# Two layers: gated linear attention, mLSTM and convolutional gated feed-forward stages

A Trainium2 kernel in Tile, and a series of changes to it. Each change is traced through the code, then its result is given.

The kernel runs `start`, `gla`, `ffn(0)`, `mlstm` and `ffn(1)` in turn over 256 context and 512 latent columns, keeping the residual in `xl` and `xc`. The fp32 operands of the projections are each split into a high and a low F32R half, and `mm3` sums three TensorE products into one PSUM tile. Projection weights arrive by `nc.sync` DMA in three `stage` slots and are split by ScalarE and VectorE, while `Tail` queues normalisation steps in `late` that are run between later matmuls. PSUM is shared by four `mm`, three `aux` and one `ada` slot of one bank each. Tile derives waits from tile accesses and slot releases, and `behind` adds order on the engine of each instruction it is given.

## The inputs

The reference program's inputs, by name, type and shape:

~~~text
x: float32 [1, 512, 1024]
c: float32 [1, 1024]
ctx: float32 [1, 256, 1024]
c_ctx: float32 [1024]
ada_w: float32 [2, 1024, 6144]
ada_b: float32 [2, 6144]
norm_mix_g: float32 [2, 1024]
norm_ffn_g: float32 [2, 1024]
gla_w_in: float32 [1, 1024, 3104]
gla_w_a2: float32 [1, 2, 16, 512]
gla_b_a2: float32 [1, 2, 512]
gla_norm_g: float32 [1, 1024]
gla_w_out: float32 [1, 1024, 1024]
mlstm_w_in: float32 [1, 1024, 3088]
mlstm_b_gate: float32 [1, 16]
mlstm_conv_w: float32 [1, 3, 1024]
mlstm_conv_b: float32 [1, 1024]
mlstm_norm_g: float32 [1, 1024]
mlstm_w_out: float32 [1, 1024, 1024]
ffn_w_up: float32 [2, 1024, 5632]
ffn_conv_w: float32 [2, 3, 3, 2816]
ffn_conv_b: float32 [2, 2816]
ffn_w_down: float32 [2, 2816, 1024]
final_norm_g: float32 [1024]
~~~

## The kernel

This version passes the check below. Parts that the changes do not touch are left out, as marked.

~~~python
from contextlib import ExitStack, contextmanager
from itertools import islice
import numpy as np
import concourse.bass as bass
from concourse import bacc, mybir
from concourse.bass_utils import run_bass_kernel_spmd
from concourse.masks import make_identity
from concourse.tile import TileContext
F32 = mybir.dt.float32
F32R = mybir.dt.float32r
BF16 = mybir.dt.bfloat16
I32 = mybir.dt.int32
AF = mybir.ActivationFunctionType
ALU = mybir.AluOpType
PSUM = bass.MemoryType.PSUM
P = 128
D = 1024
KT = D // P
SEQ = 512
CTX = 256
TOK = SEQ + CTX
W_GRID = 64
ROWS = SEQ // W_GRID
NH = 4
DK = 128
DV = 256
RANK = 16
TAU = 16.0
D_FF = 2816
FT = D_FF // P
EPS = 1e-6
NPAIR = TOK // P
CPAIR = CTX // P
QSCALE = DK ** -0.5
EXP_LN = "natural_log_exp_and_others"
FILL0 = (1.6, 3.2, 3.2, 1.7)
FILL1 = (1.6, 1.6, 1.6, 0.7)
INS = ['x', 'c', 'ctx', 'c_ctx', 'ada_w', 'ada_b', 'norm_mix_g', 'norm_ffn_g',
# ... lines 39 to 41 left out
class TwoPools:
    def __init__(self, a, b, tags):
        self.a, self.b, self.tags = a, b, tags
    def tile(self, shape, dt, tag, name, bufs=1):
        return (self.a if tag in self.tags else self.b).tile(shape, dt, tag=tag, name=name, bufs=bufs)
class Parts:
    def __init__(self, ctx, lat):
        self.ctx, self.lat = ctx, lat
    def __getitem__(self, at):
        p, k, c = at
        return self.lat[p, k, c.start - CTX:c.stop - CTX] if c.start >= CTX else self.ctx[p, k, c]
class Filler:
    def __init__(self, *gens, side=None, every=1.9):
        self.gens, self.owed = list(gens), 0.0
        self.side, self.every, self.since = side, every, 0.0
# ... lines 57 to 66 left out
    def run(self, amount):
        self.owed += amount
        while self.owed > 0 and self.gens:
            self.step()
    def through(self, gen):
        while gen in self.gens:
            self.step()
        self.owed = min(self.owed, 0.0)
    def drain(self):
        while self.gens:
            self.step()
        for _ in self.side or ():
            pass
def drain(gen):
    for _ in gen:
        pass
class Norm:
    def __init__(self, tail, seg, acc):
        self.tail, self.seg, self.b = tail, seg, tail.b
        self.name = f"{tail.name}{seg}"
        self.n = SEQ if seg == 3 else 256
        self.acc = acc
        self.xs = self.b.x_seg(seg)
        self.ps = None
    def square(self, k):
        nc = self.b.nc
        acc = self.acc[k == KT - 1]
        if k in (0, KT - 1):
            nc.scalar.activation(acc, self.xs[k], AF.Square)
            return
        sq = self.tail.sq[k % 2][:, :self.n]
        nc.scalar.activation(sq, self.xs[k], AF.Square)
        (nc.vector if k > 4 else nc.gpsimd).tensor_tensor(acc, acc, sq, op=ALU.add)
    def stat(self, spread=True):
        b, nc = self.b, self.b.nc
        nt = self.n // P
        at = self.n % 512
        if not self.ps:
            for t in range(nt):
                for i in range(2):
                    self.sums(i, t)
        ps = self.ps[0]
        r = self.r = b.pw.tile([P, 4], F32, tag="nr", name=f"nr_{self.name}", bufs=2)[:, :nt]
        if len(self.ps) == 1:
            b.inv_sqrt(r, ps[:, at:at + nt * P:P], D)
        else:
            for t, p in enumerate(self.ps):
                b.inv_sqrt(r[:, t:t + 1], p[:, t * P:t * P + 1], D)
        if not spread:
            return
        for t in range(nt):
            nc.tensor.matmul(ps[:, t * P:(t + 1) * P], r[:, t:t + 1].to_broadcast([P, P]), b.ident,
                             start=True, stop=True)
        self.rb = ps[:, :self.n]
# ... lines 121 to 126 left out
    def mod(self, k):
        b, nc, seg = self.b, self.b.nc, self.seg
        l, which = self.tail.l, self.tail.which
        s = 1 if seg == 2 else 0
        t = b.nt[k % len(b.nt)][:, :self.n]
        out, by = t, lambda v: v
        if seg == 3 and l == 1:
            out, by = t.rearrange("p (w r) -> p r w", r=ROWS), lambda v: v.rearrange("p (r w) -> p r w", r=ROWS)
        nc.vector.scalar_tensor_tensor(out, by(self.xs[k]), b.A[(l, which)][:, k, s:s + 1], by(self.rb),
                                       op0=ALU.mult, op1=ALU.mult)
        if seg == 2:
            h = [v[:, k, 0:CTX] for v in b.h]
        elif seg == 3:
            h = [v[:, k, CTX:TOK] for v in b.h]
        else:
            h = [v[:, k, CTX + seg * 256:CTX + seg * 256 + 256] for v in b.h]
        B = b.shift(l, which, k, s)
        if k in (1, 3, 5):
            nc.scalar.activation(t, t, AF.Identity, bias=B)
            b.split(h[0], h[1], t, eng=nc.gpsimd)
        else:
            b.last_mod = b.split(h[0], h[1], t, bias=B)
# ... lines 149 to 160 left out
    def store(self):
        b, nc = self.b, self.b.nc
        o = [b.pw.tile([P, D], F32, tag="stage", name=f"fo{self.name}{p}", bufs=3) for p in range(2)]
        for i, ps in enumerate(self.turned):
            p, c = i % 2, slice(i // 2 * 512, i // 2 * 512 + 512)
            if p:
# ... lines 167 to 171 left out
class Tail:
    def __init__(self, b, l, which, segs, nt=None):
        self.b, self.l, self.which = b, l, which
        self.at = {(1, 0): 1, (0, 1): 1, (1, 1): 4}.get((l, which))
        self.name = f"{l}{which}"
        scr = [b.pw.tile([P, 512], F32, tag=tag, name=f"scr_{tag}{i}_{self.name}", bufs=n)
               for tag, n in (("ada_w", 3), ("ada_sum", 2)) for i in range(n)]
        two = [[t[:, 0:256], t[:, 256:512]] for t in scr]
        acc, self.sq = ([two[0], scr[1:3]], scr[3:]) if segs == (2, 3) else (list(zip(*two[:2])), two[2])
        b.nt = self.nt = nt or two[3] + two[4]
        self.norms = [Norm(self, seg, a) for seg, a in zip(segs, acc)]
        if which != "fin" and (l, which) != (1, 1):
            b.new_h(self.name)
        b.late = []
    def after(self, si, m):
        n, end = self.norms[si], m == KT - 1
        prev = self.norms[si - 1] if si else None
        n.square(m)
        if self.which == "fin":
# ... lines 191 to 198 left out
            if end:
                if si:
                    for t in range(2):
                        n.sums(0, t, True)
                n.gain(m)
                if si:
                    for t in range(2):
                        n.sums(1, t, True)
                    self.b.late = [lambda: n.stat(False), n.store]
        else:
            late = self.b.late
            self.b.run_late(min(2, len(late) - KT - 1) if m < self.at else 1 if m == self.at else 2)
            if end:
                self.b.late += [n.stat] + [lambda k=k: n.mod(k) for k in range(KT)]
class Body:
    def __init__(self, tc, a, out, es):
        self.tc, self.nc, self.a, self.out = tc, tc.nc, a, out
        nc = tc.nc
        self.pc = es.enter_context(tc.tile_pool(name="const", bufs=1))
        self.pw = es.enter_context(tc.tile_pool(name="w", bufs=1))
        self.es = es
        self.consts()
    def mm_tile(self, name):
        return self.ps.tile([P, 512], F32, tag="mm", name=name, bufs=4)
    def aux_tile(self, name):
        return self.ps.tile([P, 512], F32, tag="aux", name=name, bufs=3)
    def start_tile(self, name):
        self.turn = (self.turn + 1) % 6
        return self.mm_tile(name) if self.turn < 4 else self.aux_tile(name)
    def consts(self):
        nc, pc = self.nc, self.pc
        self.ident = pc.tile([P, P], F32, tag="ident", name="ident")
        make_identity(nc, self.ident)
        self.ones = pc.tile([P, 32], F32, tag="ones", name="ones")
        nc.vector.memset(self.ones, 1.0)
        self.eps = pc.tile([P, 1], F32, tag="eps", name="eps")
        nc.vector.memset(self.eps, EPS)
        self.junk = pc.tile([P, 1], F32, tag="junk", name="junk")
        self.A = {(0, 1): pc.tile([P, KT, 2], F32, tag="A01", name="A01")}
        self.mgb = pc.tile([64, 2], F32, tag="mgb", name="mgb")
    def split(self, hi, lo, src, bias=None, eng=None):
        nc = self.nc
        if bias is None:
            return (nc.scalar.copy(hi, src),
                    (eng or nc.vector).tensor_tensor(lo, src, hi.bitcast(F32), op=ALU.subtract))
        return (nc.scalar.activation(hi, src, AF.Identity, bias=bias),
                nc.vector.scalar_tensor_tensor(lo, src, bias, hi.bitcast(F32), op0=ALU.add, op1=ALU.subtract))
    @contextmanager
    def behind(self, *ins):
        with ExitStack() as es:
            for i in ins:
                es.enter_context(self.tc.issue_after(i.ins))
            yield
    def load_w(self, src, name, kind="", bufs=3, later=False, more=None, eng=None):
        nc = self.nc
        parts = [x.rearrange("(k p) c -> p k c", p=P) for x in (src, more) if x is not None]
        nk, C = parts[0].shape[1], sum(x.shape[2] for x in parts)
        st = self.w_tile(self.pw, F32, "stage", f"st_{name}", 3, nk, C)
        at = 0
        for x in parts:
            nc.sync.dma_start(st[:, :, at:at + x.shape[2]], x)
            at += x.shape[2]
        if later:
            return lambda: self.split_w(st, name, kind, bufs, eng)
        return self.split_w(st, name, kind, bufs, eng)
    def w_tile(self, pool, dt, tag, name, bufs, nk, C):
        t = pool.tile([P, 1024], dt, tag=tag, name=name, bufs=bufs)
        return t[:, :nk * C].rearrange("p (k c) -> p k c", k=nk)
    def split_w(self, st, name, kind, bufs, eng):
        _, nk, C = st.shape
        pw = self.pd if kind else self.pw
# ... lines 270 to 272 left out
        return hi, lo
    def mm3(self, ps, wl, wr, start, stop):
        nc = self.nc
        nc.tensor.matmul(ps, wl[0], wr[0], start=start, stop=False)
        nc.tensor.matmul(ps, wl[0], wr[1], start=False, stop=False)
        nc.tensor.matmul(ps, wl[1], wr[0], start=False, stop=stop)
    def projT_steps(self, ps, w, h, cols):
        for k in range(KT):
            self.mm3(ps, (w[0][:, k, :], w[1][:, k, :]),
                     (h[0][:, k, cols], h[1][:, k, cols]), k == 0, k == KT - 1)
            yield 3 * (cols.stop - cols.start) / 2400
    def projT(self, *args):
        drain(self.projT_steps(*args))
    def vec_table(self, rows, name, pool=None):
        return self.vec_turn(*self.vec_load(rows, name, pool=pool))
    def vec_load(self, rows, name, dma=None, pool=None):
        nc = self.nc
        n = sum(r.shape[0] for r in rows)
        raw = (pool or self.pw).tile([n, P], F32, tag=f"vraw{name if pool else ''}", name=f"vr_{name}")
# ... lines 292 to 296 left out
    def vec_turn(self, raw, n, name):
# ... lines 298 to 300 left out
        t = self.vt.get(name) or self.pc.tile([P, n], F32, tag=f"vt_{name}", name=f"vt_{name}")
        nc.vector.tensor_copy(t, ps[:, :n])
        return t
    def blocks(self, ap):
        return ap.rearrange("(n p) -> n p", p=P)
# ... lines 306 to 331 left out
    def ffn_vectors(self, l):
# ... lines 333 to 341 left out
        return taps[:9], taps[9]
    def run_late(self, n=9):
        for f in self.late[:max(n, 0)]:
            f()
        self.late = self.late[max(n, 0):]
    def ada_setup(self):
        nc, pc = self.nc, self.pc
        self.sil = pc.tile([P, KT, 32], F32, tag="sil", name="sil")
# ... lines 350 to 353 left out
    def ada_load(self, l, blks, k0, nk, pool):
        w = self.a['ada_w'][l]
        st = pool.tile([P, nk, len(blks) * P], F32, tag="astage", name=f"ast{l}_{blks[0]}_{k0}", bufs=4)
# ... lines 357 to 371 left out
    def ada_tile(self, name):
        return self.ps.tile([P, 512], F32, tag="ada", name=name, bufs=1)
    def ada_loads(self, l, blks, pool):
        return [self.ada_load(l, blks, k0, 4, pool) for k0 in range(0, KT, 4)]
    def ada_piece(self, l, blks, pool, sts):
# ... lines 377 to 382 left out
        ev = pool.tile([P, P], F32, tag="adaev", name=f"aev{l}_{blks[0]}", bufs=1)
# ... lines 384 to 392 left out
    def ada_seq(self, parts):
        nc = self.nc
        steps = [(l, part, half, k) for l, part in parts for half in range(2) for k in range(KT)]
        def load(l, part, half, k):
            st = self.pw.tile([P, 512], F32, tag="ada_w", name=f"ast{l}_{part}{half}{k}", bufs=3)
# ... lines 398 to 402 left out
        for i, (l, part, half, k) in enumerate(steps):
# ... lines 404 to 408 left out
            if k == 0:
                acc = [self.pw.tile([P, 512], F32, tag="ada_sum", name=f"asum{s}_{nm}", bufs=2) for s in range(len(c))]
# ... lines 411 to 423 left out
            ev = self.pw.tile([P, 256], F32, tag="adaev", name=f"aev{nm}", bufs=1)
# ... lines 425 to 440 left out
    def ada_step(self, n=1):
        for _ in range(n):
            next(self.ada, None)
    def make_A(self, l, which, b0, n, ns=2):
        nc = self.nc
        key = (l, which)
        if key not in self.A:
            self.A[key] = self.pc.tile([P, KT, 2], F32, tag=f"A{l}{which}", name=f"A{l}{which}")
        g = (self.nmix if which == 0 else self.nffn)[l]
        at = (8 if which == 0 else 32) + b0
        nc.vector.scalar_tensor_tensor(
            self.A[key][:, b0:b0 + n, :ns], self.mod[l][:, at:at + n, :ns], 1.0,
            g[:, b0:b0 + n].unsqueeze(2).to_broadcast([P, n, ns]), op0=ALU.add, op1=ALU.mult)
    def shift(self, l, which, k, s):
        return self.mod[l][:, (0 if which == 0 else 24) + k, s:s + 1]
    def gate(self, l, which, m, s):
        return self.mod[l][:, (16 if which == 0 else 40) + m, s:s + 1]
    def inv_sqrt(self, r, ss, n):
        nc = self.nc
        nc.scalar.activation(r, ss, AF.Sqrt, bias=self.eps, scale=1.0 / n)
        nc.vector.reciprocal(r, r)
    def sqrt_next(self, t):
        self.nc.scalar.activation(self.junk, t[:, -1:], AF.Sqrt, bias=self.eps, scale=0.0)
# ... lines 464 to 469 left out
    def update(self, xv, ps, gate):
        self.nc.vector.scalar_tensor_tensor(xv, ps, gate, xv, op0=ALU.mult, op1=ALU.add)
    def start(self, pool):
        nc = self.nc
        xr = pool.tile([P, KT, TOK], F32, tag="xr", name="xr")
# ... lines 475 to 479 left out
        def load_x(seg):
            src = self.a['ctx'][0] if seg == 2 else self.a['x'][0][seg * 256:seg * 256 + 256]
            xin[seg] = pool.tile([P, 2, D], F32, tag="xin", name=f"xin{seg}", bufs=3)
            nc.sync.dma_start(xin[seg], src.rearrange("(t p) d -> p t d", p=P))
        def weights(i):
            return self.load_w(self.a['gla_w_in'][0][i * 256:(i + 1) * 256, 2 * NH * DK:2 * NH * DK + 2 * DV],
                               f"v01{i}", later=True)
        def squares(seg):
            ss[seg] = pool.tile([P, 2], F32, tag="xss", name=f"xss{seg}", bufs=3)
# ... lines 489 to 496 left out
        def turn(seg):
            for k in range(0, KT, 2):
# ... lines 499 to 504 left out
                cp(view(seg, k), ps.rearrange("p (i t) -> p i t", i=2))
        def spread(*segs):
            ps = self.start_tile(f"xrb{segs[0]}")
            for i, seg in enumerate(segs):
                rbs[seg] = ps[:, i * 256:i * 256 + 256]
                for t in range(2):
                    nc.tensor.matmul(rbs[seg][:, t * P:(t + 1) * P], ss[seg][:, t:t + 1].to_broadcast([P, P]),
                                     self.ident, start=True, stop=True)
        def scale(k, *segs):
            for seg in segs:
                nc.vector.tensor_tensor(xr[:, k:k + 2, cols(seg)], view(seg, k),
                                        rbs[seg].unsqueeze(1).to_broadcast([P, 2, 256]), op=ALU.mult)
        def modulate(i, *parts):
            for k in (2 * i, 2 * i + 1):
                for s, c in parts:
                    A, B = self.A[(0, 0)][:, k, s:s + 1], self.shift(0, 0, k, s)
# ... lines 521 to 575 left out
    def out_weights(self, l, h, to=None):
        w_out = self.a['mlstm_w_out' if l else 'gla_w_out'][0]
        ws = []
        for i in range(2):
            src = w_out[h * DV + i * P:h * DV + (i + 1) * P, :]
            if to is None:
                hi, lo = self.load_w(src, f"wo{l}{h}{i}")
                ws.append([[v[:, 0, j * 512:j * 512 + 512] for j in range(2)] for v in (hi, lo)])
                continue
            st = self.pw.tile([P, 1, D], F32, tag="stage", name=f"st_wo{l}{h}{i}", bufs=3)
            self.nc.sync.dma_start(st, src.rearrange("(k p) c -> p k c", p=P))
            hi, lo = to[4 * i:4 * i + 2], to[4 * i + 2:4 * i + 4]
            for j in range(2):
                self.split(hi[j], lo[j], st[:, 0, j * 512:j * 512 + 512])
            ws.append([hi, lo])
        return ws
    def out_proj(self, l, h, acts, segs, tail=None, w=None):
        w = w or self.out_weights(l, h)
        his, los = acts[h]
        for si, kind in enumerate(segs):
            for m in range(KT):
                j, mc = m // 4, slice(m % 4 * P, (m % 4 + 1) * P)
                ps = self.mm_tile(f"po{l}{h}{m}{kind}")
                if l == 0:
                    c0, n = {"L": (CTX, SEQ), "A": (CTX, 256), "B": (CTX + 256, 256), "C": (0, CTX)}[kind]
                    mov = lambda t: t[:, c0:c0 + n]
                    xv = self.xc[:, m, :] if kind == "C" else self.xl[:, m, c0 - CTX:c0 - CTX + n]
                    pv = ps[:, :n]
                else:
                    r0, nr = {"L": (0, ROWS), "A": (0, 4), "B": (4, 4)}[kind]
                    n, c0 = nr * W_GRID, r0 * W_GRID
                    mov = lambda t: t[:, c0:c0 + n]
                    xv = self.xl[:, m, c0:c0 + n]
                    pv = ps[:, :n]
                for i in range(2):
                    self.mm3(ps[:, :n], (w[i][0][j][:, mc], w[i][1][j][:, mc]), (mov(his[i]), mov(los[i])),
                             i == 0, i == 1)
                self.update(xv, pv, self.gate(l, 0, m, 1 if kind == "C" else 0))
                if tail:
                    tail.after(si, m)
                yield 6 * n / 2400
    def head_square(self, pool, l, h, o, p):
        if p == 0:
            self.ss = pool.tile([P, NPAIR], F32, tag="hss", name=f"hss{l}{h}", bufs=2)
        sq = pool.tile([P, DV + 80 * l], BF16, tag="hsq", name=f"hsq{l}{h}{p}", bufs=1)[:, :DV]
        self.nc.scalar.activation(sq, o[:, p, :], AF.Square, accum_out=self.ss[:, p:p + 1])
    def head_norm(self, pool, l, h, o, npair):
        nc, ss = self.nc, self.ss
        rr = pool.tile([P, NPAIR], F32, tag="hrr", name=f"hrr{l}{h}", bufs=2)
        self.inv_sqrt(rr[:, :npair], ss[:, :npair], DV)
        for p in range(npair):
            nc.vector.tensor_scalar(o[:, p, :], o[:, p, :], rr[:, p:p + 1], None, op0=ALU.mult)
    def head_gate(self, pool, l, h, o, npair, gate, g, bufs, acts, segs=None):
        nc = self.nc
        n = npair * P
        his, los = acts[h] = [], []
        for i in range(2):
            his.append(pool.tile([P, n], F32R, tag="hhi", name=f"hhi{l}{h}{i}", bufs=bufs))
            los.append(pool.tile([P, n], F32R, tag="hlo", name=f"hlo{l}{h}{i}", bufs=bufs))
        def turn(i, p0, pn):
            ps = self.aux_tile(f"hps{l}{h}{i}{p0}")
            dst = ps.rearrange("p (r w) -> p w r", w=W_GRID)
            for p in range(p0, p0 + pn):
                nc.tensor.transpose(dst[:, p * 16:p * 16 + 16, :] if l else ps[:, (p - p0) * P:(p - p0 + 1) * P],
                                    o[:, p, i * P:(i + 1) * P], self.ident)
            return ps
        def times(i, ps, p0, pn):
            t = gate[i][:, p0 * P:(p0 + pn) * P]
            nc.vector.scalar_tensor_tensor(t, ps, g[:, 2 * h + i:2 * h + i + 1], t, op0=ALU.mult, op1=ALU.mult)
        if l and segs:
            ps = [turn(i, 0, npair) for i in range(2)]
            yield 0.22 * npair
            for p0, pn in segs:
                c = slice(p0 * P, (p0 + pn) * P)
                for i in range(2):
                    times(i, ps[i][:, c], p0, pn)
                    self.split(his[i][:, c], los[i][:, c], gate[i][:, c])
            return
        if segs:
            for p0, pn in segs:
                c = slice(p0 * P, (p0 + pn) * P)
                for i in range(2):
                    times(i, turn(i, p0, pn)[:, :pn * P], p0, pn)
                    self.split(his[i][:, c], los[i][:, c], gate[i][:, c])
                    yield 0.11 * pn
            return
        for i in range(2):
            for p0 in range(0, npair, 4):
                pn = min(4, npair - p0)
                times(i, turn(i, p0, pn)[:, :pn * P], p0, pn)
                yield 0.11 * pn
            self.split(his[i], los[i], gate[i])
    def v_proj(self, vt, w_in, col0, name, gates=None):
# ... lines 669 to 671 left out
        C = DV + (gates[1] if gates else 0)
# ... lines 673 to 688 left out
    def gla_masks(self, pc):
        nc = self.nc
        m = pc.tile([P, 2, P], F32, tag="mask2", name="mask2")
# ... lines 692 to 697 left out
    def scan_mask(self, pool):
        nc = self.nc
        m = pool.tile([P, TOK + 64], BF16, tag="smask", name="smask")
# ... lines 701 to 703 left out
    def gla_a2_load(self, pool):
        nc = self.nc
        raw = pool.tile([32, 2, NH * DK], F32, tag="a2raw", name="a2raw")
# ... lines 707 to 710 left out
    def gla_a2(self, keep, raw):
        nc = self.nc
        w2 = keep.tile([96, 2, NH * DK], F32R, tag="a2", name="a2")
# ... lines 714 to 717 left out
    def gla_za(self, keep, pool):
        nc, a = self.nc, self.a
        w = self.pw.tile([P, 2, 512], F32, tag="stage", name="zaw", bufs=3)[:, 0, 0:256].rearrange("p (k c) -> p k c", k=KT)
        nc.sync.dma_start(w, a['gla_w_in'][0][:, 3072:3104].rearrange("(k p) c -> p k c", p=P))
        wh = self.pw.tile([P, 2, 512], F32R, tag="whi", name="zawh", bufs=3)[:, 0, :].rearrange("p (k c) -> p k c", k=KT)
        nc.scalar.copy(wh[:, :, 0:32], w)
        nc.vector.tensor_tensor(wh[:, :, 32:64], w, wh[:, :, 0:32].bitcast(F32), op=ALU.subtract)
        zs = keep.tile([96, TOK], F32R, tag="zs", name="zs")
        for c0, n in ((CTX, SEQ), (0, CTX)):
            c = slice(c0, c0 + n)
            ps = (self.aux_tile if c0 else self.ada_tile)(f"za{c0}")
            for k in range(KT):
                nc.tensor.matmul(ps[0:64, :n], wh[:, k, :], self.h[0][:, k, c], start=(k == 0), stop=False,
# ... lines 731 to 733 left out
            lo = pool.tile([32, SEQ], F32, tag="zalo", name=f"zalo{c0}", bufs=2)
            z = pool.tile([32, SEQ], F32, tag="zaf", name=f"zaf{c0}", bufs=2)
# ... lines 736 to 741 left out
    def gla_gates(self, pool, h, zs, w2, smask):
        nc = self.nc
        m = pool.tile([P, 2, TOK], F32, tag="gm", name=f"gm{h}", bufs=2)
        e = pool.tile([P, 2, TOK], F32, tag="ge", name=f"ge{h}", bufs=2)
# ... lines 746 to 759 left out
        g = pool.tile([P, 2, NPAIR], F32, tag="gg", name=f"gg{h}", bufs=2)
        mid = pool.tile([P, 2, NPAIR], F32, tag="gmid", name=f"gmid{h}", bufs=1)
# ... lines 762 to 775 left out
    def gla_vt(self, pool, h):
        return pool.tile([P, NPAIR, DV], F32, tag="vt", name=f"vt{h}", bufs=2)
# ... lines 778 to 795 left out
    def gla_r(self, pool, h, rg):
# ... lines 797 to 799 left out
        for i in range(2):
            col0 = 2 * NH * DK + NH * DV + h * DV + i * P
            w = self.load_w(w_in[:, col0:col0 + P], f"gr{h}{i}")
            r = pool.tile([P, TOK], F32, tag=f"rg{i}", name=f"rg{h}{i}", bufs=1)
# ... lines 804 to 811 left out
    def gla_scan(self, pool, h, hats, vt, steps, scb, free):
# ... lines 813 to 815 left out
        def keys(d, s):
# ... lines 817 to 819 left out
            kt[d, s] = pool.tile([P, P], F32, tag="ktok", name=f"ktok{h}{d}{p}", bufs=3)
            nc.scalar.copy(kt[d, s], kp[:, :P])
        def state(d, s):
# ... lines 823 to 826 left out
            S[d][nx] = pool.tile([P, DV], F32, tag=f"S{d}", name=f"S{h}{d}{nx}", bufs=(2, 5)[d])
# ... lines 828 to 833 left out
        def scores(p):
# ... lines 835 to 841 left out
            sc = pool.tile([P, P], F32, tag="sc", name=f"sc{h}{p}", bufs=2)
# ... lines 843 to 852 left out
        o = self.o = pool.tile([P, NPAIR, DV], F32, tag="o", name=f"o{h}", bufs=1)
# ... lines 854 to 874 left out
    def gla(self, vps, last):
        with ExitStack() as es:
            pool = es.enter_context(self.tc.tile_pool(name="gla", bufs=1))
            hpa = es.enter_context(self.tc.tile_pool(name="gla_a", bufs=1))
            vts = {h: self.gla_vt(hpa, h) for h in range(2)}
            with self.tc.tile_pool(name="za", bufs=1) as zp:
# ... lines 881 to 883 left out
                scb = [pool.tile([P, 2, P], F32, tag=f"scb{i}", name=f"scb{i}") for i in range(2)]
# ... lines 885 to 888 left out
            with self.tc.tile_pool(name="gla_b", bufs=1) as hpb:
# ... lines 890 to 903 left out
                for h in range(NH):
                    if h in (1, 2):
                        self.fv[h - 1] = self.ffn_vectors(h - 1)
                    if h < NH - 1:
                        gates[h + 1] = self.gla_gates(hp, h + 1, zs, w2, smask)
                    fill = [self.gla_v(hp, h + 1, vts)] if 0 < h < NH - 1 else []
                    if h:
                        fill += [finish, self.gla_r(hp, h, rg), out(h - 1, "L")]
                    else:
                        fill += [self.gla_r(hp, h, rg)]
                    if h < NH - 1:
                        fill += [self.gla_qk(hp, h + 1, gates, hats)]
                    if h:
                        fill += [out(h - 1, "C")]
                    fill = Filler(*fill, side=ada((13, 27, 27, 13)[h]))
                    if h == NH - 1:
                        wo = self.out_weights(0, h, [t[:, i, :] for t in (
                            hp.tile([P, 3, 512], F32R, tag=tag, name=f"wo_{tag}", bufs=2) for tag in ("gm", "ge", "vt"))
                            for i in range(3)])
                    last = finish
                    for _ in self.gla_scan(hp, h, hats[h], vts[h], gates[h][2], scb, lambda: fill.through(last)):
                        fill.run(FILL0[h])
                    self.head_norm(hp, 0, h, self.o, NPAIR)
                    fill.drain()
                    finish = self.head_gate(hp, 0, h, self.o, NPAIR, rg[h], self.gla_g, 2, acts,
                                            ((0, 2), (2, 4)) if h == NH - 1 else None)
                self.ahead = {0: tuple(self.load_up(0, 0, g) for g in (1, 0)), 1: (self.load_up(0, 1, 1), None)}
                drain(finish)
                spare = hp.tile([P, 3, 512], F32, tag="o", name="spare")
                drain(self.out_proj(0, 3, acts, "CL", Tail(self, 0, 1, (2, 3), [spare[:, i, :] for i in range(3)]), wo))
                assert len(self.late) == KT + 1
    def ml_gate_bias(self):
        nc = self.nc
        nc.gpsimd.memset(self.mgb, 0.0)
        for d in range(2):
            for kind in range(2):
                src = self.a['mlstm_b_gate'][0, 8 * kind + 4 * d:8 * kind + 4 * d + 4]
                for p in range(NPAIR):
                    nc.sync.dma_start(self.mgb[32 * d + 4 * p:32 * d + 4 * p + 4, kind:kind + 1],
                                        src.rearrange("(c o) -> c o", o=1))
    def ml_rows(self, pool, rpool, values, products):
        nc = self.nc
        R = 64
        def T(nm, n=P, dt=F32, rows=R, pl=rpool):
            return pl.tile([rows, n], dt, tag=nm, name=nm)
        gt = rpool.tile([P, 2, R], F32, tag="mgt", name="mgt")
# ... lines 950 to 957 left out
        X = mybir.AxisListType.X
# ... lines 959 to 962 left out
        by_h = rpool.tile([P, 4, 4], F32, tag="by_h", name="by_h")
# ... lines 964 to 966 left out
        by_p = rpool.tile([P, 4, 8], F32, tag="by_p", name="by_p")
# ... lines 968 to 973 left out
        give = rpool.tile([8, 2, 8, 4], F32, tag="give", name="give")
        for d in range(2):
            nc.vector.tensor_copy(give[:, d], self.ident[:8, 4 * d:4 * d + 4].unsqueeze(1).to_broadcast([8, 8, 4]))
        sel = pool.tile([P, 8, P], F32R, tag="sel", name="sel")
        def half(t, d):
            return t[32 * d:32 * d + 32]
        def rev(t, d):
            return half(t, d)[:, ::-1] if d else half(t, d)
# ... lines 982 to 994 left out
        F = e
# ... lines 996 to 1004 left out
        put = rpool.tile([R, 2, NPAIR], F32, tag="put", name="put")
# ... lines 1006 to 1028 left out
        tk = pool.tile([R, 3, P], F32, tag="tk", name="tk")
        rw = rpool.tile([R, 2, P], F32, tag="rw", name="rw")
        both = rpool.tile([P, 2, P], F32R, tag="both", name="both")
# ... lines 1032 to 1041 left out
        rows = pool.tile([P, 2, NPAIR, P], F32R, tag="stk", name="mstk")
# ... lines 1043 to 1048 left out
        def columns():
# ... lines 1050 to 1052 left out
            col = pool.tile([P, 3, R], F32, tag="col", name="mcol")
# ... lines 1054 to 1063 left out
    def ml_wk(self, h):
        return self.load_w(self.a['mlstm_w_in'][0][:, NH * DK + h * DK:NH * DK + (h + 1) * DK], f"mk{h}")
    def ml_qk(self, pool, h, qk, w=None):
# ... lines 1067 to 1070 left out
        kpad = pool.tile([P, TOK + 4], F32, tag="kpad", name=f"kpad{h}", bufs=1)
        for c in (0, CTX + 1, CTX + 2, TOK + 3):
            nc.gpsimd.memset(kpad[:, c:c + 1], 0.0)
        kT = pool.tile([P, TOK], F32, tag="kT", name=f"kT{h}", bufs=2)
# ... lines 1075 to 1080 left out
        qpad = pool.tile([P, SEQ + 2], F32, tag="qpad", name=f"qpad{h}", bufs=1)
        for c in (0, SEQ + 1):
            nc.gpsimd.memset(qpad[:, c:c + 1], 0.0)
        qT = pool.tile([P, SEQ], F32, tag="qT", name=f"qT{h}", bufs=2)
# ... lines 1085 to 1090 left out
    def ml_v(self, pool, h, vts, gates=None):
        vt = vts[h] = pool.tile([P, NPAIR, DV + 1], F32, tag="mvt", name=f"mvt{h}", bufs=2)
# ... lines 1093 to 1095 left out
    def ml_o(self, pool, h, og):
# ... lines 1097 to 1099 left out
        for i in range(2):
            col0 = 2 * NH * DK + NH * DV + h * DV + i * P
            w = self.load_w(w_in[:, col0:col0 + P], f"mo{h}{i}")
            t = pool.tile([P, SEQ], F32, tag=f"og{i}", name=f"og{h}{i}", bufs=1)
# ... lines 1104 to 1110 left out
    def ml_scan(self, pool, h, rows, kT, qT, vt, free):
# ... lines 1112 to 1114 left out
        LP = SEQ // P
        lat = slice(CTX, TOK)
        Wt, qh, dec = [], [], []
        for d in range(2):
# ... lines 1119 to 1128 left out
            q_ = pool.tile([P, SEQ], F32, tag=f"qh{d}", name=f"qh{h}{d}", bufs=1)
            nc.vector.tensor_tensor(q_, qT, wb, op=ALU.mult)
            qh.append(q_)
            dc = pool.tile([P, NPAIR], F32, tag="dec", name=f"dec{h}{d}", bufs=4)
# ... lines 1133 to 1135 left out
            wt = pool.tile([P, LP, P], F32, tag=f"Wt{d}", name=f"Wt{h}{d}", bufs=1)
# ... lines 1137 to 1147 left out
        def keys(d, s):
# ... lines 1149 to 1151 left out
            kt[d, s] = pool.tile([P, P], F32, tag="mktok", name=f"mktok{h}{d}{p}", bufs=3)
            nc.scalar.mul(kt[d, s], kp[:, :P], col(1, p, d))
        def state(d, s):
# ... lines 1155 to 1158 left out
            C[d][nx] = pool.tile([P, DV + 1], F32, tag=f"C{d}", name=f"C{h}{d}{nx}", bufs=4)
# ... lines 1160 to 1181 left out
        o = self.o = pool.tile([P, LP, DV], F32, tag="mlo", name=f"mlo{h}", bufs=1)
        for p in range(LP):
            c = slice(p * P, (p + 1) * P)
            for d in range(2):
# ... lines 1186 to 1188 left out
                r = pool.tile([P, 1], F32, tag="mr", name=f"mr{h}{p}{d}", bufs=4)
# ... lines 1190 to 1198 left out
                yield
    def ml_last(self, acts):
        w = self.out_weights(1, NH - 2)
        self.new_h("11")
        self.ahead = {0: [self.load_up(1, 0, g, [v[:, :, (1 - g) * P:(2 - g) * P] for v in self.h]) for g in (1, 0)],
                      1: self.load_up(1, 1, 1)}
        yield from self.out_proj(1, NH - 2, acts, "L", w=w)
    def load_up(self, l, c, gate, to=None):
        src = self.a['ffn_w_up'][l][:, gate * D_FF + c * P:gate * D_FF + (c + 1) * P]
        name = f"{'ag'[gate]}{l}{c}"
        if to is None:
            return self.load_w(src, name)
        st = self.w_tile(self.pw, F32, "stage", f"st_{name}", 3, KT, P)
        self.nc.sync.dma_start(st, src.rearrange("(k p) c -> p k c", p=P))
        self.split(*to, st)
        return to
    def mlstm(self):
        with ExitStack() as es:
            pool = es.enter_context(self.tc.tile_pool(name="ml", bufs=1))
            hpa = es.enter_context(self.tc.tile_pool(name="ml_a", bufs=1))
            qk, vts, og, acts = {}, {}, {}, {}
            t = pool.tile([P, 2 * TOK], F32, tag="stk", name="nt_stk")
            self.nt = [t[:, :TOK], t[:, TOK:]]
            t = pool.tile([P, 2 * NH * P], F32, tag="sel", name="nt_sel")
            self.nt += [t[:, 0:512], t[:, 512:1024]]
            with self.tc.tile_pool(name="mlr", bufs=1) as rpool:
# ... lines 1225 to 1229 left out
            with self.tc.tile_pool(name="ml_b", bufs=1) as hpb:
# ... lines 1231 to 1236 left out
                for h in range(NH):
# ... lines 1238 to 1249 left out
                    if h == NH - 1:
                        to = [(self.pc, "xc", 1, 4), (hp, "mvt", 2, 3), (hp, "kT", 2, 1)]
                        wo = self.out_weights(1, h, [t[:, i, :] for pl, tag, bufs, n in to for t in (
                            pl.tile([P, n, 512], F32R, tag=tag, name=f"wo_{tag}", bufs=bufs),) for i in range(n)])
# ... lines 1254 to 1264 left out
    def ffn(self, l):
# ... lines 1266 to 1270 left out
        G = 4
        n_act = 2 * max(groups)
        off = 0 if ctx else CTX
        streams = [(CTX, SEQ)] + ([(0, CTX)] if ctx else [])
        parts = [(0, CTX), (CTX, SEQ)] if ctx else [(CTX, 256), (CTX + 256, 256)]
        with self.tc.tile_pool(name="ffn", bufs=1) as pool:
            self.pd = pool
            if ctx:
                self.pad(56, pool)
            gp = [pool.tile([P, ROWS + 2, W_GRID + 2], F32, tag=f"gp{i}", name=f"gp{i}") for i in range(2)]
            gc = [pool.tile([P, CTX + 2], F32, tag="gc", name="gc")] if ctx else []
            for t in gp + gc:
                nc.gpsimd.memset(t, 0.0)
            ahead = self.ahead
            def weights(c, kind=""):
                g, v = ahead.pop(c, (None, None))
                n = 4 if kind else 3
                g = g or self.load_w(w_up[:, D_FF + c * P:D_FF + (c + 1) * P], f"g{l}{c}", kind, n)
                return g, v or self.load_w(w_up[:, c * P:(c + 1) * P], f"a{l}{c}", kind, n)
            def project(c, w, nm):
                out = {}
                for c0, n in streams:
                    out[c0] = self.mm_tile(f"f{nm}{l}{c}{c0}")[:, :n]
                    self.projT(out[c0], w, self.h, slice(c0, c0 + n))
                    if l == 0 and c > 3:
                        self.ada_step()
                return out
            def gate(c, ps):
                g, gcx = gp[c % 2], gc[0] if ctx else None
                for c0, n in streams:
                    if c0:
                        nc.scalar.copy(g[:, 1:ROWS + 1, 1:W_GRID + 1], ps[c0].rearrange("p (r w) -> p r w", r=ROWS))
                    else:
                        nc.scalar.copy(gcx[:, 1:CTX + 1], ps[c0])
                acc = pool.tile([P, TOK], F32, tag="acc", name=f"acc{l}{c}", bufs=2)
                for c0, n in streams:
                    o = acc[:, c0:c0 + n]
                    if c0:
                        o = o.rearrange("p (r w) -> p r w", r=ROWS)
                        srcs = [(3 * i + j, g[:, i:i + ROWS, j:j + W_GRID]) for i in range(3) for j in range(3)]
                    else:
                        srcs = [(3 + j, gcx[:, j:j + CTX]) for j in range(3)]
                    for i, (t, s) in enumerate(srcs):
                        tw = taps[t][:, c:c + 1]
                        if i == 0:
                            nc.vector.tensor_scalar(o, s, tw, None, op0=ALU.mult)
                        else:
                            nc.vector.scalar_tensor_tensor(o, s, tw, o, op0=ALU.mult, op1=ALU.add)
                    nc.scalar.activation(acc[:, c0:c0 + n], acc[:, c0:c0 + n], AF.Gelu_apprx_tanh,
                                         bias=cb[:, c:c + 1])
                if c == FT - 1:
                    self.sqrt_next(acc)
                return acc
            def value(c, ps, acc):
                act = {}
                for c0, n in streams:
                    cs, x = slice(c0, c0 + n), "l" if c0 else "c"
                    if not (c0 or c):
                        self.pad(104, pool)
                    act[c0] = [pool.tile([P, n], F32R, tag=f"a{y}{x}", name=f"a{y}{x}{l}{c}", bufs=n_act)
                               for y in ("hi", "lo")]
                    nc.vector.tensor_tensor(acc[:, cs], ps[c0], acc[:, cs], op=ALU.mult)
                    self.split(*act[c0], acc[:, cs])
                return act
# ... lines 1335 to 1340 left out
            def up_pair(c, before):
                wg, wa = zip(weights(c), weights(c + 1))
                accs = [gate(c + i, project(c + i, wg[i], "g")) for i in range(2)]
                first = value(c, project(c, wa[0], "a"), accs[0])
# ... lines 1345 to 1347 left out
            def up_start():
                ws = [w for c in range(2) for w in weights(c, "d" if c and ctx else "")]
                if ctx:
                    self.nt = [pool.tile([P, m], F32, tag=tag, name=f"nt{i}_01", bufs=n)
                               for tag, m, n in (("acc", TOK, 2), ("ahil", SEQ, n_act)) for i in range(2)]
                lat = [get(f"fs{l}{i}") for i, get in enumerate(
                    [self.mm_tile] * 4 if ctx else [self.mm_tile, self.ada_tile, self.mm_tile, self.aux_tile])]
                cx = [get(f"fsc{l}{i}") for i, get in enumerate([self.aux_tile, self.ada_tile])] if ctx else None
                ps = [{CTX: lat[i]} for i in range(4)]
                accs, acts = {}, {}
                def finish(i):
                    if i % 2:
                        acts[i // 2] = value(i // 2, ps[i], accs[i // 2])
                    else:
                        accs[i // 2] = gate(i // 2, ps[i])
                for c0, n in parts:
                    cs = slice(c0, c0 + n)
                    if ctx:
                        for i in range(4):
                            ps[i][0] = cx[i % 2][:, i // 2 * CTX:i // 2 * CTX + CTX]
                        for pair in ((0, 2), (1, 3)) if c0 else ((0, 1), (2,), (3,)):
                            for k in range(KT):
                                for i in pair:
                                    self.mm3(ps[i][c0], (ws[i][0][:, k, :], ws[i][1][:, k, :]),
                                             (self.h[0][:, k, cs], self.h[1][:, k, cs]), k == 0, k == KT - 1)
                                    if not c0:
                                        self.run_late(1)
                        continue
                    if c0 > CTX:
                        self.run_late()
                        for i in (0, 2, 1, 3):
                            self.projT(lat[i][:, c0 - CTX:c0 - CTX + n], ws[i], self.h, cs)
                            if i < 2:
                                with self.behind(*self.last_mod):
                                    ahead[2 + i] = weights(2 + i)
                            finish(i)
                        continue
                    for k in range(KT):
                        for i, w in enumerate(ws):
                            self.mm3(lat[i][:, c0 - CTX:c0 - CTX + n], (w[0][:, k, :], w[1][:, k, :]),
                                     (self.h[0][:, k, cs], self.h[1][:, k, cs]), k == 0, k == KT - 1)
                        self.run_late(2)
                if ctx:
                    with self.behind(*self.last_mod):
                        for c in (2, 3):
                            ahead[c] = weights(c)
                    for i in (0, 2, 1, 3):
                        finish(i)
                return [acts[c] for c in range(2)]
            def down(blocks, tail=None):
                w = [self.load_w(w_dn[c * P:(c + 1) * P, :], f"d{l}{c}", "d", 4) for c, _ in blocks]
                for si, (c0, n) in enumerate(parts if tail else streams):
# ... lines 1400 to 1414 left out
                def before():
                    if pend and c + n in ends and (l == 1 or c + n < FT):
                        down(pend)
                        pend.clear()
# ... lines 1419 to 1432 left out
            if l == 0:
                self.ml_gate_bias()
                spare = [pool.tile([P, ROWS + 2, W_GRID + 2], F32, tag=f"gp{i}", name=f"spare{i}").rearrange(
                    "p r w -> p (r w)") for i in range(2)] + [pool.tile([P, TOK], F32, tag="acc", name="spare2", bufs=2)]
# ... lines 1437 to 1441 left out
    def new_h(self, name):
        lat = [self.pc.tile([P, KT, SEQ], F32R, tag=f"h{x}_", name=f"h{x}_{name}") for x in ("hi", "lo")]
        if not hasattr(self, "mod"):
            self.mod = [self.pc.tile([P, 48, 2], F32, tag=f"mod{l}", name=f"mod{l}") for l in range(2)]
            self.vt = {"v1": self.pc.tile([P, 40], F32, tag="vt_v1", name="vt_v1")}
        ctx = [self.pc.tile([P, KT, CTX], F32R, tag=f"c{x}_", name=f"c{x}_{name}") for x in ("hi", "lo")]
        self.h = [Parts(*x) for x in zip(ctx, lat)]
    def pad(self, n, pool):
        self.nc.gpsimd.memset(pool.tile([P, n], F32, tag=f"pad{n}", name=f"pad{n}"), 0.0)
    def run(self):
        pc = self.pc
        self.xl = pc.tile([P, KT, SEQ], F32, tag="xl", name="xl")
        self.xc = pc.tile([P, KT, CTX], F32, tag="xc", name="xc")
        tc = self.tc
        self.ps = self.es.enter_context(tc.tile_pool(name="ps", bufs=1, space=PSUM))
        self.turn = -1
        self.new_h("00")
        with tc.tile_pool(name="start", bufs=1) as pool:
            vps, last = self.start(pool)
        self.gla(vps, last)
        self.ffn(0)
        self.mlstm()
        self.ffn(1)
def kernel(**inputs):
    nc = bacc.Bacc("TRN2", target_bir_lowering=False, num_devices=1)
    arrays, a = {}, {}
    for name in INS:
        v = np.ascontiguousarray(inputs[name])
        arrays[f"in_{name}_dram"] = v
        a[name] = nc.dram_tensor(f"in_{name}_dram", v.shape, mybir.dt.from_np(v.dtype), kind="ExternalInput").ap()
    out = nc.dram_tensor("out_0_dram", (SEQ, D), F32, kind="ExternalOutput").ap()
# ... lines 1473 to 1478 left out
~~~

## The check

Each version is built for the chip and then run in the instruction-level simulator with its race detector on. The run must end, and the outputs must be finite and agree with the reference within bounds. A version can fail by a data race (a PSUM bank conflict among them), a semaphore race, a deadlock, NaN or inf, wrong values, a read of memory that it has not written, or a refusal by the build. The simulator fills memory that was never written with NaN and refuses most reads of bytes that still belong to an earlier tile. Tile gives a tile its slot at its first write; tiles of one tag take their slots in the order in which the code first writes them, while other ready work may be reordered; a deadlock over slots is found when the kernel is built.

## Change 1, to the kernel above

~~~diff
--- before.py
+++ after.py
@@ -96,7 +96,7 @@
             return
         sq = self.tail.sq[k % 2][:, :self.n]
         nc.scalar.activation(sq, self.xs[k], AF.Square)
-        (nc.vector if k > 4 else nc.gpsimd).tensor_tensor(acc, acc, sq, op=ALU.add)
+        self.b.last_sum = (nc.vector if k > 4 else nc.gpsimd).tensor_tensor(acc, acc, sq, op=ALU.add)
     def stat(self, spread=True):
         b, nc = self.b, self.b.nc
         nt = self.n // P
@@ -172,7 +172,8 @@
 class Tail:
     def __init__(self, b, l, which, segs, nt=None):
         self.b, self.l, self.which = b, l, which
-        self.at = {(1, 0): 1, (0, 1): 1, (1, 1): 4}.get((l, which))
+        self.at = {(1, 0): 1, (0, 1): 1, (1, 1): 3}.get((l, which))
+        self.pace = KT if (l, which) == (0, 1) else 2
         self.name = f"{l}{which}"
         scr = [b.pw.tile([P, 512], F32, tag=tag, name=f"scr_{tag}{i}_{self.name}", bufs=n)
                for tag, n in (("ada_w", 3), ("ada_sum", 2)) for i in range(n)]
@@ -207,7 +208,7 @@
                     self.b.late = [lambda: n.stat(False), n.store]
         else:
             late = self.b.late
-            self.b.run_late(min(2, len(late) - KT - 1) if m < self.at else 1 if m == self.at else 2)
+            self.b.run_late(min(2, len(late) - KT - 1) if m < self.at else 1 if m == self.at else self.pace)
             if end:
                 self.b.late += [n.stat] + [lambda k=k: n.mod(k) for k in range(KT)]
 class Body:
@@ -595,7 +596,8 @@
         for si, kind in enumerate(segs):
             for m in range(KT):
                 j, mc = m // 4, slice(m % 4 * P, (m % 4 + 1) * P)
-                ps = self.mm_tile(f"po{l}{h}{m}{kind}")
+                late = tail and l == 0 and kind == "L" and m > 5
+                ps = (self.aux_tile if late else self.mm_tile)(f"po{l}{h}{m}{kind}")
                 if l == 0:
                     c0, n = {"L": (CTX, SEQ), "A": (CTX, 256), "B": (CTX + 256, 256), "C": (0, CTX)}[kind]
                     mov = lambda t: t[:, c0:c0 + n]
@@ -1281,12 +1283,13 @@
             gc = [pool.tile([P, CTX + 2], F32, tag="gc", name="gc")] if ctx else []
             for t in gp + gc:
                 nc.gpsimd.memset(t, 0.0)
-            ahead = self.ahead
+            ahead = {} if ctx else self.ahead
             def weights(c, kind=""):
-                g, v = ahead.pop(c, (None, None))
+                if c in ahead:
+                    return ahead.pop(c)
                 n = 4 if kind else 3
-                g = g or self.load_w(w_up[:, D_FF + c * P:D_FF + (c + 1) * P], f"g{l}{c}", kind, n)
-                return g, v or self.load_w(w_up[:, c * P:(c + 1) * P], f"a{l}{c}", kind, n)
+                g = self.load_w(w_up[:, D_FF + c * P:D_FF + (c + 1) * P], f"g{l}{c}", kind, n)
+                return g, self.load_w(w_up[:, c * P:(c + 1) * P], f"a{l}{c}", kind, n)
             def project(c, w, nm):
                 out = {}
                 for c0, n in streams:
@@ -1346,13 +1349,15 @@
                 before()
                 return [first, value(c + 1, ps, accs[1])]
             def up_start():
-                ws = [w for c in range(2) for w in weights(c, "d" if c and ctx else "")]
+                ws = list(weights(0))
+                with self.behind(*[self.last_sum] if ctx else []):
+                    ws += weights(1, "d" if ctx else "")
                 if ctx:
                     self.nt = [pool.tile([P, m], F32, tag=tag, name=f"nt{i}_01", bufs=n)
                                for tag, m, n in (("acc", TOK, 2), ("ahil", SEQ, n_act)) for i in range(2)]
                 lat = [get(f"fs{l}{i}") for i, get in enumerate(
                     [self.mm_tile] * 4 if ctx else [self.mm_tile, self.ada_tile, self.mm_tile, self.aux_tile])]
-                cx = [get(f"fsc{l}{i}") for i, get in enumerate([self.aux_tile, self.ada_tile])] if ctx else None
+                cx = [get(f"fsc{l}{i}") for i, get in enumerate([self.ada_tile, self.aux_tile])] if ctx else None
                 ps = [{CTX: lat[i]} for i in range(4)]
                 accs, acts = {}, {}
                 def finish(i):
@@ -1362,16 +1367,18 @@
                         accs[i // 2] = gate(i // 2, ps[i])
                 for c0, n in parts:
                     cs = slice(c0, c0 + n)
+                    if not c0:
+                        for i, w in enumerate(ws):
+                            ps[i][0] = cx[i // 2][:, i % 2 * CTX:i % 2 * CTX + CTX]
+                            for _ in self.projT_steps(ps[i][0], w, self.h, cs):
+                                self.run_late(1)
+                        continue
                     if ctx:
-                        for i in range(4):
-                            ps[i][0] = cx[i % 2][:, i // 2 * CTX:i // 2 * CTX + CTX]
-                        for pair in ((0, 2), (1, 3)) if c0 else ((0, 1), (2,), (3,)):
+                        for pair in ((0, 2), (1, 3)):
                             for k in range(KT):
                                 for i in pair:
-                                    self.mm3(ps[i][c0], (ws[i][0][:, k, :], ws[i][1][:, k, :]),
+                                    self.mm3(lat[i], (ws[i][0][:, k, :], ws[i][1][:, k, :]),
                                              (self.h[0][:, k, cs], self.h[1][:, k, cs]), k == 0, k == KT - 1)
-                                    if not c0:
-                                        self.run_late(1)
                         continue
                     if c0 > CTX:
                         self.run_late()
~~~

The change reloads the first FFN weights inside `ffn(0)`, orders part of them behind `last_sum`, speeds up the late steps, and moves the late output projections and the context projections to other PSUM tiles. Two things are to be checked: whether the `aux` slots come free in first-write order, and whether each accumulation group in a `cx` bank ends before the next one starts there.

The condition `late = tail and l == 0 and kind == "L" and m > 5` selects m = 6 and m = 7, two tiles for three `aux` slots. The one reader of each is the `self.update` that follows its matmuls, which needs no later tile. With `self.pace` at 8, the context's `stat` runs at m = 1 and its eight `mod` steps at m = 2, before both tiles. The nine latent steps left in `late` run in `up_start` during the eight steps of i = 0 and the first of i = 1. `cx[1]`, the only `aux` tile of `cx`, is first written at i = 2, and its readers in `finish` come after the latent matmuls into `lat`, four `mm` tiles, which need no further `aux` tile. `last_sum` is the add of k = 6, traced before the weights placed behind it. Each slot comes free without a later `aux` tile.

`cx[i // 2]` holds i = 0 and 1 in one bank, i = 2 and 3 in the other. The Trainium skill, "PSUM — Partial Sum Buffer", says a starting matmul clears the written-bits, not the data, of its 2 KiB bank. `projT_steps` runs k = 0 to 7 of one i before the next begins, so a finished group keeps its sums.

Verdict: it passes the check.

Result: the version passed the check.

## Change 2, to the kernel above

~~~diff
--- before.py
+++ after.py
@@ -722,7 +722,7 @@
         wh = self.pw.tile([P, 2, 512], F32R, tag="whi", name="zawh", bufs=3)[:, 0, :].rearrange("p (k c) -> p k c", k=KT)
         nc.scalar.copy(wh[:, :, 0:32], w)
         nc.vector.tensor_tensor(wh[:, :, 32:64], w, wh[:, :, 0:32].bitcast(F32), op=ALU.subtract)
-        zs = keep.tile([96, TOK], F32R, tag="zs", name="zs")
+        zs = keep.tile([96, KT * P], F32R, tag="zs", name="zs")[:, :TOK]
         for c0, n in ((CTX, SEQ), (0, CTX)):
             c = slice(c0, c0 + n)
             ps = (self.aux_tile if c0 else self.ada_tile)(f"za{c0}")
@@ -917,9 +917,13 @@
                         fill += [out(h - 1, "C")]
                     fill = Filler(*fill, side=ada((13, 27, 27, 13)[h]))
                     if h == NH - 1:
-                        wo = self.out_weights(0, h, [t[:, i, :] for t in (
-                            hp.tile([P, 3, 512], F32R, tag=tag, name=f"wo_{tag}", bufs=2) for tag in ("gm", "ge", "vt"))
-                            for i in range(3)])
+                        gm, ge, vt = [hp.tile([P, 3, 512], F32R, tag=tag, name=f"wo_{tag}", bufs=2)
+                                      for tag in ("gm", "ge", "vt")]
+                        a2, z = [pool.tile([P, 2, 512], F32R, tag=tag, name=f"wo_{tag}") for tag in ("a2", "zs")]
+                        wo = self.out_weights(0, h, [t[:, i, :] for t, n in ((gm, 3), (a2, 2), (z, 2)) for i in range(n)]
+                                              + [vt[:, 2, :]])
+                        self.ahead = {1: (self.load_up(0, 1, 1, [
+                            t[:, 0:2, :].rearrange("p a (k c) -> p (a k) c", c=P) for t in (vt, ge)]), None)}
                     last = finish
                     for _ in self.gla_scan(hp, h, hats[h], vts[h], gates[h][2], scb, lambda: fill.through(last)):
                         fill.run(FILL0[h])
@@ -927,7 +931,6 @@
                     fill.drain()
                     finish = self.head_gate(hp, 0, h, self.o, NPAIR, rg[h], self.gla_g, 2, acts,
                                             ((0, 2), (2, 4)) if h == NH - 1 else None)
-                self.ahead = {0: tuple(self.load_up(0, 0, g) for g in (1, 0)), 1: (self.load_up(0, 1, 1), None)}
                 drain(finish)
                 spare = hp.tile([P, 3, 512], F32, tag="o", name="spare")
                 drain(self.out_proj(0, 3, acts, "CL", Tail(self, 0, 1, (2, 3), [spare[:, i, :] for i in range(3)]), wo))
~~~

The change widens `zs`, spreads head 3's output weights over `gm`, `a2`, `zs` and `vt`, and preloads one gate weight into `vt` and `ge` instead of three weights through `load_w`. Two things are to be checked: whether the weight in `wo_vt` and `wo_ge` stays intact until `up_start` has read it, and whether `gla_gates` finishes reading `a2` and `zs` before `out_weights` writes their slots.

`load_up` puts the gate weight of chunk 1 into `vt` and `ge`, tiles of pools that close with `gla`. In `ffn(0)`, `ahead = self.ahead` hands it out as `ws[2]`, whose last read is the latent pass `((0, 2), (1, 3)) if c0`. The `ffn` pool opens on the SBUF those closed pools leave, so Tile keeps the weight intact by holding back the `ffn` tiles until that read. The latent pass needs the `mod` steps in `late`. They write `self.nt`, made of `acc` and `ahil` tiles in `ffn`. Storage waits for the pass, the pass for `mod`, and `mod` for storage.

Chunk 1's value weight, kind `"d"`, also goes to `ffn`, so its `stage` tile is not split. Both weights of chunk 2 stay staged behind `self.last_mod`. That fills three of three slots, and chunk 3's gate DMA has none. `cx[1]` keeps the one `ada` slot because `finish` is not reached.

`gla_gates` is last called at h = 2 and `out_weights` writes at h = 3, after the release of `a2` and `zs`. That place holds; the build deadlocks at the first.

Verdict: it deadlocks.

Result: the version deadlocked.

~~~text
DeadlockException: Deadlock detected!
Tile st_g03_4369 (needed by I-4370, InstDMACopy from kernel.py::259) is waiting for a slot of tag 'stage' of pool 'w' (bufs=3); all of that tag's slots are held by st_a01_4106, st_a02_4363, st_g02_4357.
Tile ada1_00_5238 (needed by I-5239, InstMatmult from kernel.py::423) is waiting for a slot of tag 'ada' of pool 'ps' (bufs=1); all of that tag's slots are held by fsc01_4121.
Tile asum0_1_01_5317 (needed by I-5319, InstActivation from kernel.py::412) is waiting for a slot of tag 'ada_sum' of pool 'w' (bufs=2); all of that tag's slots are held by asum0_1_00_4734, asum1_1_00_4735.
Tile ast1_013_5346 (needed by I-5347, InstDMACopy from kernel.py::399) is waiting for a slot of tag 'ada_w' of pool 'w' (bufs=3); all of that tag's slots are held by ast1_010_4964, ast1_011_4993, ast1_012_5315.
[cut]
~~~

## Change 3, on top of change 1

~~~diff
--- before.py
+++ after.py
@@ -919,9 +919,13 @@
                         fill += [out(h - 1, "C")]
                     fill = Filler(*fill, side=ada((13, 27, 27, 13)[h]))
                     if h == NH - 1:
-                        wo = self.out_weights(0, h, [t[:, i, :] for t in (
-                            hp.tile([P, 3, 512], F32R, tag=tag, name=f"wo_{tag}", bufs=2) for tag in ("gm", "ge", "vt"))
-                            for i in range(3)])
+                        gm, ge, vt = [hp.tile([P, 3, 512], F32R, tag=tag, name=f"wo_{tag}", bufs=2)
+                                      for tag in ("gm", "ge", "vt")]
+                        a2, z = [pool.tile([P, 2, 512], F32R, tag=tag, name=f"wo_{tag}") for tag in ("a2", "zs")]
+                        wo = self.out_weights(0, h, [t[:, i, :] for t, n in ((gm, 3), (a2, 2), (z, 2)) for i in range(n)]
+                                              + [vt[:, 2, :]])
+                        self.ahead = {1: (self.load_up(0, 1, 1, [
+                            t[:, 0:2, :].rearrange("p a (k c) -> p (a k) c", c=P) for t in (vt, ge)]), None)}
                     last = finish
                     for _ in self.gla_scan(hp, h, hats[h], vts[h], gates[h][2], scb, lambda: fill.through(last)):
                         fill.run(FILL0[h])
@@ -929,7 +933,6 @@
                     fill.drain()
                     finish = self.head_gate(hp, 0, h, self.o, NPAIR, rg[h], self.gla_g, 2, acts,
                                             ((0, 2), (2, 4)) if h == NH - 1 else None)
-                self.ahead = {0: tuple(self.load_up(0, 0, g) for g in (1, 0)), 1: (self.load_up(0, 1, 1), None)}
                 drain(finish)
                 spare = hp.tile([P, 3, 512], F32, tag="o", name="spare")
                 drain(self.out_proj(0, 3, acts, "CL", Tail(self, 0, 1, (2, 3), [spare[:, i, :] for i in range(3)]), wo))
~~~

The change spreads head 3's output weights over `gm`, `a2`, `zs` and `vt`, and replaces the `self.ahead` loads by one gate weight split into `vt` and `ge`. Two things are to be checked: whether `ffn(0)` takes its weights only from storage that is live when it reads them, and whether `a2` and `zs` have had their last read by `gla_gates` before `out_weights` writes their slots.

In `ffn(0)` the line `ahead = {} if ctx else self.ahead` yields an empty dictionary, so `weights(0)` and `weights(1, "d" if ctx else "")` load all four weights anew. The first two go to pool `w` with 3 buffers, the other two to `self.pd`, the open `ffn` pool, with 4. The weight split into `vt` and `ge` has no reader in `ffn(0)`, and its storage is free once that split and the output projection, which reads `vt[:, 2, :]`, have ended. Every weight `up_start` reads lies in a pool that is still open.

`gates[h + 1] = self.gla_gates(hp, h + 1, zs, w2, smask)` stands under `if h < NH - 1`, so its last call is at h = 2. The new tiles are written at h = 3, and `gla_scan` is passed neither `zs` nor `w2`. Each tag has one buffer, sized to the largest tile, 2 x 512 x 4 = 4096 bytes, and a new tile gets it after all readers of the old one. The eight slices are 3 of `gm`, 2 of `a2`, 2 of `z` and `vt[:, 2, :]`; the gate weight uses only indices 0 and 1 of `vt` and `ge`, so none overlap.

Verdict: it passes the check.

Result: the version passed the check.

## Change 4, on top of change 3

~~~diff
--- before.py
+++ after.py
@@ -724,7 +724,7 @@
         wh = self.pw.tile([P, 2, 512], F32R, tag="whi", name="zawh", bufs=3)[:, 0, :].rearrange("p (k c) -> p k c", k=KT)
         nc.scalar.copy(wh[:, :, 0:32], w)
         nc.vector.tensor_tensor(wh[:, :, 32:64], w, wh[:, :, 0:32].bitcast(F32), op=ALU.subtract)
-        zs = keep.tile([96, TOK], F32R, tag="zs", name="zs")
+        zs = keep.tile([96, KT * P], F32R, tag="zs", name="zs")[:, :TOK]
         for c0, n in ((CTX, SEQ), (0, CTX)):
             c = slice(c0, c0 + n)
             ps = (self.aux_tile if c0 else self.ada_tile)(f"za{c0}")
@@ -1360,7 +1360,7 @@
                                for tag, m, n in (("acc", TOK, 2), ("ahil", SEQ, n_act)) for i in range(2)]
                 lat = [get(f"fs{l}{i}") for i, get in enumerate(
                     [self.mm_tile] * 4 if ctx else [self.mm_tile, self.ada_tile, self.mm_tile, self.aux_tile])]
-                cx = [get(f"fsc{l}{i}") for i, get in enumerate([self.ada_tile, self.aux_tile])] if ctx else None
+                cx = [get(f"fsc{l}{i}") for i, get in enumerate([self.aux_tile, self.ada_tile])] if ctx else None
                 ps = [{CTX: lat[i]} for i in range(4)]
                 accs, acts = {}, {}
                 def finish(i):
@@ -1370,18 +1370,16 @@
                         accs[i // 2] = gate(i // 2, ps[i])
                 for c0, n in parts:
                     cs = slice(c0, c0 + n)
-                    if not c0:
-                        for i, w in enumerate(ws):
-                            ps[i][0] = cx[i // 2][:, i % 2 * CTX:i % 2 * CTX + CTX]
-                            for _ in self.projT_steps(ps[i][0], w, self.h, cs):
-                                self.run_late(1)
-                        continue
                     if ctx:
-                        for pair in ((0, 2), (1, 3)):
+                        for i in range(4):
+                            ps[i][0] = cx[i % 2][:, i // 2 * CTX:i // 2 * CTX + CTX]
+                        for pair in ((0, 2), (1, 3)) if c0 else ((0, 1), (2,), (3,)):
                             for k in range(KT):
                                 for i in pair:
-                                    self.mm3(lat[i], (ws[i][0][:, k, :], ws[i][1][:, k, :]),
+                                    self.mm3(ps[i][c0], (ws[i][0][:, k, :], ws[i][1][:, k, :]),
                                              (self.h[0][:, k, cs], self.h[1][:, k, cs]), k == 0, k == KT - 1)
+                                    if not c0:
+                                        self.run_late(1)
                         continue
                     if c0 > CTX:
                         self.run_late()
~~~

The change widens the `zs` tile, swaps the two PSUM tiles of `cx`, and returns the context projections in `up_start` to the paired order with late steps between. Two things are to be checked: whether `cx[0]` and `Norm.stat` get their `aux` slots without waiting on each other, and whether each accumulation group in a `cx` bank ends before the next one starts there.

`cx[0]` now comes from `aux` and is first written by i = 0 at k = 0; the first `self.run_late(1)`, which runs `Norm.stat`, follows that `mm3`. The three slots last held the context's `stat` tile and the output projections of m = 6 and m = 7. The context's eight `mod` steps ran at m = 2, because `self.pace` is 8, so `cx[0]` finds that slot free. The projection of m = 6 is released by its `self.update`, and `stat` takes that slot. `cx[0]` stays held until `finish`, but `stat` needs none of it, and the matmuls that fill `cx[0]` need nothing of `stat`. The two do not wait on each other in a circle.

`cx[i % 2]` puts i = 0 and 2 in one bank, at columns 0 and 256, and i = 1 and 3 in the other. The pair `(0, 1)` alternates between two banks with one open group in each. Both end at k = 7 before `(2,)` starts, and `(3,)` follows. A start clears written-bits, not data, so finished sums remain. The widened `zs` is cut back with `[:, :TOK]`, the same 768 columns as before.

Verdict: it passes the check.

Result: the version passed the check.

## Change 5, to the kernel above

~~~diff
--- before.py
+++ after.py
@@ -173,6 +173,7 @@
     def __init__(self, b, l, which, segs, nt=None):
         self.b, self.l, self.which = b, l, which
         self.at = {(1, 0): 1, (0, 1): 1, (1, 1): 4}.get((l, which))
+        self.pace = KT if (l, which) == (0, 1) else 2
         self.name = f"{l}{which}"
         scr = [b.pw.tile([P, 512], F32, tag=tag, name=f"scr_{tag}{i}_{self.name}", bufs=n)
                for tag, n in (("ada_w", 3), ("ada_sum", 2)) for i in range(n)]
@@ -722,7 +723,7 @@
         wh = self.pw.tile([P, 2, 512], F32R, tag="whi", name="zawh", bufs=3)[:, 0, :].rearrange("p (k c) -> p k c", k=KT)
         nc.scalar.copy(wh[:, :, 0:32], w)
         nc.vector.tensor_tensor(wh[:, :, 32:64], w, wh[:, :, 0:32].bitcast(F32), op=ALU.subtract)
-        zs = keep.tile([96, TOK], F32R, tag="zs", name="zs")
+        zs = keep.tile([96, KT * P], F32R, tag="zs", name="zs")[:, :TOK]
         for c0, n in ((CTX, SEQ), (0, CTX)):
             c = slice(c0, c0 + n)
             ps = (self.aux_tile if c0 else self.ada_tile)(f"za{c0}")
@@ -920,6 +921,8 @@
                         wo = self.out_weights(0, h, [t[:, i, :] for t in (
                             hp.tile([P, 3, 512], F32R, tag=tag, name=f"wo_{tag}", bufs=2) for tag in ("gm", "ge", "vt"))
                             for i in range(3)])
+                        self.ahead = {1: (self.load_up(0, 1, 1, [
+                            pool.tile([P, KT, P], F32R, tag=tag, name=f"up_{tag}") for tag in ("a2", "zs")]), None)}
                     last = finish
                     for _ in self.gla_scan(hp, h, hats[h], vts[h], gates[h][2], scb, lambda: fill.through(last)):
                         fill.run(FILL0[h])
@@ -927,7 +930,6 @@
                     fill.drain()
                     finish = self.head_gate(hp, 0, h, self.o, NPAIR, rg[h], self.gla_g, 2, acts,
                                             ((0, 2), (2, 4)) if h == NH - 1 else None)
-                self.ahead = {0: tuple(self.load_up(0, 0, g) for g in (1, 0)), 1: (self.load_up(0, 1, 1), None)}
                 drain(finish)
                 spare = hp.tile([P, 3, 512], F32, tag="o", name="spare")
                 drain(self.out_proj(0, 3, acts, "CL", Tail(self, 0, 1, (2, 3), [spare[:, i, :] for i in range(3)]), wo))
~~~

The change sets a `pace` attribute, widens `zs`, and replaces the `self.ahead` loads by one gate weight split into new tiles under the `a2` and `zs` tags. Two things are to be checked: whether `gla_gates` finishes reading `a2` and `zs` before `load_up` writes their slots, and whether `up_a2` and `up_zs` stay intact until `up_start` has read them.

`gla_gates` is called under `if h < NH - 1`, last at h = 2, and `load_up` writes at h = 3. The tags `a2` and `zs` have one buffer each, so `up_a2` and `up_zs` get it after those readers. That place holds. `self.pace` has no reader.

`up_a2` and `up_zs` belong to pool `gla`, which closes before `ffn` opens on the SBUF it leaves. `ahead = self.ahead` still hands them out as `ws[2]`, last read in the latent pass `((0, 2), (1, 3)) if c0`. Tile keeps them intact, so the `ffn` tiles wait for this pass. The pass reads latent columns that the `mod` steps in `late` write, and `mod` first writes `self.nt`, four tiles of `ffn`. Each waits for the next in a circle.

Of the three `stage` slots, one holds chunk 1's value weight, whose kind `"d"` destination is also in `ffn`. Two hold chunk 2's weights, ordered after `self.last_mod`. Chunk 3's gate DMA finds no slot. `cx[1]` is never evacuated by `finish`, so the single `ada` slot stays taken, and the build stops.

Verdict: it deadlocks.

Result: the version deadlocked.

~~~text
DeadlockException: Deadlock detected!
Tile st_g03_4369 (needed by I-4370, InstDMACopy from kernel.py::260) is waiting for a slot of tag 'stage' of pool 'w' (bufs=3); all of that tag's slots are held by st_a01_4106, st_a02_4363, st_g02_4357.
Tile ada1_00_5238 (needed by I-5239, InstMatmult from kernel.py::424) is waiting for a slot of tag 'ada' of pool 'ps' (bufs=1); all of that tag's slots are held by fsc01_4121.
Tile asum0_1_01_5317 (needed by I-5319, InstActivation from kernel.py::413) is waiting for a slot of tag 'ada_sum' of pool 'w' (bufs=2); all of that tag's slots are held by asum0_1_00_4734, asum1_1_00_4735.
Tile ast1_013_5346 (needed by I-5347, InstDMACopy from kernel.py::400) is waiting for a slot of tag 'ada_w' of pool 'w' (bufs=3); all of that tag's slots are held by ast1_010_4964, ast1_011_4993, ast1_012_5315.
[cut]
~~~
